# A change to a kernel

A Trainium2 kernel in raw Bass. Each change is traced through the code before it is run; then its result is given, and at the end why.

## The inputs

From the reference program:

~~~python
D_MODEL = 1024
BATCH = 1
SEQ = 128
DEPTH = 2
DEC_BATCH = 1
DEC_SEQ = 256
PAST_LEN = 128
GRID_W = 64
N_EVEN = (DEPTH + 1) // 2
N_ODD = DEPTH // 2
ROPE_THETA = 10000.0
Q_BLOCK = 128
EPS = 1e-6
DN_ALPHA = (2 * DEPTH) ** 0.25
DN_BETA = (8 * DEPTH) ** -0.25
H_A = 4
D_A = 64
H_B = 8
B_NOPE = 64
B_ROPE = 32
B_V = 64
B_QRANK = 256
B_KVRANK = 128
H_C = 8
G_C = 2
D_C = 64
H_D = 8
D_D = 64
NA_ROWS = 8
NA_COLS = 16
PEER_HEADS = 8
PEER_KEYS = 128
PEER_EXPERTS = PEER_KEYS * PEER_KEYS
PEER_DKEY = 256
PEER_TOPK = 16
PEER_CHUNK = 128
EVEN_SIZES = (H_A * 2 * D_A, H_A * 2 * D_A, H_A * 2 * D_A, B_QRANK, B_KVRANK, B_ROPE)
ODD_SIZES = (H_C * D_C, G_C * D_C, G_C * D_C, H_D * D_D, H_D * D_D, H_D * D_D)
EVEN_IN = 3 * H_A * 2 * D_A + B_QRANK + B_KVRANK + B_ROPE
ODD_IN = H_C * D_C + 2 * G_C * D_C + 3 * H_D * D_D
EVEN_MIX = H_A * 2 * D_A + H_B * B_V
ODD_MIX = H_C * D_C + H_D * D_D
kernel_name = 'hybrid_diffusion_prefix_step'
~~~

The reference program's inputs, by name, type and shape:

~~~text
x_prompt: float32 [1, 128, 1024]
x_sample: float32 [1, 256, 1024]
cache_a_k: float32 [1, 1, 128, 4, 2, 64]
cache_a_v: float32 [1, 1, 128, 4, 128]
cache_b_ckv: float32 [1, 1, 128, 128]
cache_b_kr: float32 [1, 1, 128, 32]
cache_c_k: float32 [1, 1, 128, 2, 64]
cache_c_v: float32 [1, 1, 128, 2, 64]
cache_d_k: float32 [1, 1, 128, 8, 64]
cache_d_v: float32 [1, 1, 128, 8, 64]
c: float32 [1, 1024]
c_ctx: float32 [1024]
w_mod: float32 [2, 1024, 6144]
b_mod: float32 [2, 6144]
ln1_g: float32 [2, 1024]
ln1_b: float32 [2, 1024]
ln2_g: float32 [2, 1024]
ln2_b: float32 [2, 1024]
ev_w_in: float32 [1, 1024, 1952]
ev_lam_q1: float32 [1, 64]
ev_lam_k1: float32 [1, 64]
ev_lam_q2: float32 [1, 64]
ev_lam_k2: float32 [1, 64]
ev_g_sub: float32 [1, 128]
ev_g_cq: float32 [1, 256]
ev_w_uq: float32 [1, 256, 768]
ev_g_ckv: float32 [1, 128]
ev_w_ukv: float32 [1, 128, 1024]
ev_w_out: float32 [1, 1024, 1024]
od_w_in: float32 [1, 1024, 2304]
od_g_qn: float32 [1, 64]
od_g_kn: float32 [1, 64]
od_rpb: float32 [1, 8, 15, 31]
od_w_out: float32 [1, 1024, 1024]
pk_w_q: float32 [2, 1024, 2048]
pk_k1: float32 [2, 128, 128]
pk_k2: float32 [2, 128, 128]
pk_u: float32 [2, 16384, 1024]
pk_v: float32 [2, 16384, 1024]
~~~

## The kernel

This version passes the check below. Parts that the changes do not touch are left out, as marked.

~~~python
from contextlib import ExitStack
import concourse.bass as bass
from concourse import mybir
F32 = mybir.dt.float32
U32 = mybir.dt.uint32
F32R = mybir.dt.float32r
F16 = mybir.dt.float16
ALU = mybir.AluOpType
ACT = mybir.ActivationFunctionType
AX = mybir.AxisListType
P = 128
D = 1024
KC = D // P
NT = 3
TOK = NT * P
LAYERS = 2
# ... lines 17 to 20 left out
RING = 4
# ... lines 22 to 24 left out
QUARTER = 32
PIECE = TOK // QUARTER
G_N = QUARTER * TOK
SPILL = 64
G_SCALE = 16384.0
IN_W = (1952, 2304)
# ... lines 31 to 33 left out
MOD_STAGES = {"mod_b": (4, 8), "mod_c": (12, 6), "mod_d": (18, 6)}
# ... lines 35 to 70 left out
Q_GL = 2 * G_N
Q_OA = Q_GL + 2 * TOK
OA_N = KEYS * PIECE // 2
OB_N = QUARTER * PIECE // 2
# ... lines 75 to 78 left out
ARENA = max(A_N, Q_IT + 2 * TOK)
A_GT, A_LN, A_DIAG, A_WORK = A_QT, A_KT, A_P, A_QT + 2 * D
Q_GT, Q_LN, Q_DIAG, Q_WORK = 3 * D, 5 * D, 7 * D, 8 * D
SIGNALS = {
    **dict.fromkeys(("h_turned",), [6, 6, 6, 6]),
# ... lines 84 to 90 stand in the diff
    **dict.fromkeys(("rows_ps",), [2, 2, 2, 2]),
    **dict.fromkeys(("g_ps", "g_ready", "oh_ready", "e2_ready", "gelu", "w_full", "w_hi", "w_ready"), [128, 128]),
    **dict.fromkeys(("s_ps", "qs_ready"), [16, 16]),
    **dict.fromkeys(("s_ready",), [12, 12]),
    **dict.fromkeys(("pr_evicted",), [12, 15]),
    **dict.fromkeys(("o_turned", "oT_hi", "oT_ready"), [6, 6]),
    **dict.fromkeys(("it_ready", "pick_ps"), [3, 3]),
    **dict.fromkeys(("picked", "tv_ready", "tv_exp"), [1, 1]),
}
def since(name, n):
    return sum(SIGNALS[name][:n])
def build(nc, a):
    ctx = ExitStack()
    with ctx:
        sems = {}
        def sem(name):
            if name not in sems:
                sems[name] = ctx.enter_context(nc.semaphore(name))
            return sems[name]
        def sb(name, n):
            return ctx.enter_context(nc.sbuf_tensor(name, [P, n], F32))
        ring = sb("ring", RING * 1024)
        arena = sb("arena", ARENA)
        X = sb("x", 3 * D)
        def sbr(name, n):
            return ctx.enter_context(nc.sbuf_tensor(name, [P, n], F32R))
        ring_hi, ring_lo = sbr("ring_hi", RING * 1024), sbr("ring_lo", RING * 1024)
# ... lines 118 to 120 left out
        const = sb("const", C_N)
        rows = sb("rows", R_N)
        mod = sb("mod", MODS * 2)
        bmod = sb("bmod", MODS)
        cT = sb("cT", 16)
        cs = sb("cs", 16)
# ... lines 127 to 132 stand in the diff
        rr = sb("rr", 24)
        lam = sb("lam", 6)
        ss = sb("ss", 32)
        ss2 = sb("ss2", 32)
        ps = ctx.enter_context(nc.psum_tensor("ps", [P, 8, 512], F32))
# ... lines 138 to 144 left out
        Xv = X[:, :].rearrange("p (t d) -> p t d", t=NT)
# ... lines 146 to 148 left out
        modv = mod[:, :].rearrange("p (c l j k) -> p l j k c", c=2, l=LAYERS, j=6)
        def gate_room(n):
            return ar(Q_GT if n % 2 else A_GT, 2 * D).rearrange("p (c d) -> p c d", c=2)
        def norm_room(n):
            return ar(Q_LN if n % 2 else A_LN, 2 * D)
        def diag_room(n, c):
            return work_room(n) if c == 0 else ar(Q_DIAG if n % 2 else A_DIAG, D)
        def work_room(n):
            return ar(Q_WORK if n % 2 else A_WORK, D)
        def f32(x):
            return x.bitcast(F32)
        slot = [ring[:, n * 1024:(n + 1) * 1024] for n in range(RING)]
        slot_hi = [ring_hi[:, n * 1024:(n + 1) * 1024] for n in range(RING)]
        slot_lo = [ring_lo[:, n * 1024:(n + 1) * 1024] for n in range(RING)]
        GL = ar(Q_GL, 2 * TOK).rearrange("p (s t) -> p s t", s=2)
# ... lines 164 to 186 left out
        for l in range(LAYERS):
            for stage, chunks in ((("in", l), 4 * -(-IN_W[l] // 512)),
                                  *((m, 4 * MOD_STAGES[m][1]) for m in (("mod_b", "mod_c"), ("mod_d",))[l]),
                                  (("out", l), 8), (("q", l), 16), (("uv", l), 2 * KEYS)):
                start[stage], size[stage] = total, chunks
                total += chunks
        def turn_of(c):
# ... lines 194 to 199 stand in the diff
            return sem(f"slot_hi{pos}")
        def lo_done(pos):
            return sem(f"slot_lo{pos}")
        def used(pos):
            return sem(f"slot_used{pos}")
        ROUNDS = SPILL // 2
        COND = (0, 1, 1)
# ... lines 207 to 245 left out
        gl_dram = nc.dram_tensor("gelu_half", (SPILL, P, TOK), F32, kind="Internal").ap()
# ... lines 247 to 250 left out
        def _(sp):
            def load(pos, src, turn):
                sp.wait_ge(lo_done(pos), turn)
                sp.dma_start(slot[pos], src).then_inc(loaded(pos), 16)
            def stream(stage, src):
                for c in range(src.shape[0]):
                    g = start[stage] + c
                    if g < RING:
                        sp.wait_ge(mod_used(g), MOD_FIRST)
                        sp.dma_start(slot[g], src[c]).then_inc(loaded(g), 16)
                    else:
                        load(g % RING, src[c], g // RING)
            for g in range(MOD_FIRST):
                for s in range(RING):
                    if g:
                        sp.wait_ge(mod_used(s), g)
                    sp.dma_start(slot[s], a["w_mod"][g * RING + s]).then_inc(loaded(s), 16)
            for l in range(LAYERS):
                stream(("in", l), a[f"w_in{l}"])
                if l:
                    sp.wait_ge(sem("skew"), 16)
                    for r in range(4):
                        for h in range(8):
# ... lines 274 to 277 left out
                            sp.dma_start(dst, src).then_inc(sem("bias_in"), 16)
                for stage in (("mod_b", "mod_c"), ("mod_d",))[l]:
                    first, groups = MOD_STAGES[stage]
                    stream(stage, a["w_mod"][RING * first:RING * (first + groups)])
# ... lines 282 to 284 left out
                b0 = start["uv", l] // RING
                groups = SPILL // 4
                def store(i, s):
                    sp.wait_ge(sem("gelu"), i * 4 + (since("gelu", l) + s + 1))
                    sp.dma_start(gl_dram[i * 4 + s], GL[:, s % 2, :]).then_inc(sem(f"gl_stored{s % 2}"), 16)
                def fetch(i, s):
                    sp.wait_ge(sem("w_ready"), i * 4 + (since("w_ready", l) + s + 1))
                    sp.dma_start(GL[:, s % 2, :], gl_dram[i * 4 + (s + 2)]).then_inc(sem(f"gl_loaded{s % 2}"), 16)
                for c in range(8):
                    load(c % 4, u[c], b0 + c // 4)
                with sp.Fori(0, groups - 2) as i:
# ... lines 296 to 308 stand in the diff
                        load(s, v[i * 4 + (8 + s)], i + (b0 + groups + 2))
                for s, src in enumerate((u[SPILL], u[SPILL + 1], v[SPILL], u[SPILL + 2])):
                    fetch(groups - 2, s)
                    load(s, src, b0 + 2 * groups)
                for s in range(2):
                    fetch(groups - 1, s)
                load(0, v[SPILL + 1], b0 + 2 * groups + 1)
                with sp.Fori(1, ROUNDS - 1) as i:
                    load(1, u[i * 2 + (SPILL + 1)], i + (b0 + 2 * groups))
                    load(2, v[i * 2 + SPILL], i + (b0 + 2 * groups))
                    load(3, u[i * 2 + (SPILL + 2)], i + (b0 + 2 * groups))
                    load(0, v[i * 2 + (SPILL + 1)], i + (b0 + 2 * groups + 1))
                for pos, src in ((1, u[KEYS - 1]), (2, v[KEYS - 2]), (3, v[KEYS - 1])):
                    load(pos, src, b0 + 2 * groups + ROUNDS - 1)
        @block.gpsimd
        def _(pool):
# ... lines 325 to 329 left out
            pool.dma_start(Xv, a["x"].rearrange("(t p) d -> p t d", p=P)).then_inc(sem("x_in"), 16)
# ... lines 331 to 335 left out
            def split(first, last):
                def four(t):
                    for s in range(RING):
                        pool.wait_ge(hi_done(s), t + 1)
                        pool.tensor_tensor(slot_lo[s], slot[s], f32(slot_hi[s]), ALU.subtract
                                           ).then_inc(lo_done(s), 1)
                first, last = first // RING, min(last, total) // RING
                if last - first > 4:
                    with pool.Fori(first, last) as t:
                        four(t)
                else:
                    for t in range(first, last):
                        four(t)
            def ahead(stage, first=0, last=None):
                split(start[stage] + first + RING, start[stage] + (size[stage] if last is None else last) + RING)
            def features(n):
                for t in range(NT):
                    pool.wait_ge(sem("xhi_act"), since("xhi_act", n) + t + 1)
                    r = slice(P * t, P * t + P)
                    pool.tensor_tensor(xl[:, 4:8, r], HF[:, 4:8, r], f32(xh[:, 4:8, r]), ALU.subtract
                                       ).then_inc(sem("xlo_pool"), 1)
# ... lines 357 to 362 stand in the diff
                features(n)
                pool.dma_start(TAB, a["table"]).then_inc(sem("table_in"), 16)
                if l == 0:
                    pool.dma_start(CA[:, 0, :], a["cache_a_k"]).then_inc(sem("cache0"), 16)
# ... lines 367 to 374 left out
                ahead(("in", l))
# ... lines 376 to 391 left out
                for stage in (("mod_b", "mod_c"), ("mod_d",))[l]:
                    ahead(stage)
                pool.wait_ge(sem(f"state{l}"), 64)
                pool.wait_ge(sem("o_ready"), since("o_ready", n + 1) + 24)
# ... lines 396 to 402 stand in the diff
                ahead(("uv", l), 0, late)
# ... lines 404 to 411 stand in the diff
        def _(pe):
            mm = pe.matmul
            pe.wait_ge(sem("silu_ready"), 1)
            csv = cs[:, :].rearrange("p (k c) -> p k c", k=KC)
            def parts(out, x, y, first, last, check=False):
                mm(out, x[0], y[0], start=first, stop=False, skip_group_check=check)
                mm(out, x[0], y[1], start=False, stop=False, skip_group_check=check)
                return mm(out, x[1], y[0], start=False, stop=last, skip_group_check=check)
# ... lines 420 to 428 left out
            def mod_chunk(stage, n):
                g, q = MOD_STAGES[stage][0] + n // 4, n % 4
                c = start[stage] + n
                pe.wait_ge(lo_done(c % RING), turn_of(c))
                if q == 0:
                    pe.wait_ge(sem("mod_rows"), g - 1)
                for k in range(2):
                    x = cs_parts[:, 4 * (2 * q + k):4 * (2 * q + k) + P]
                    r = slice(512 * k, 512 * k + 512)
                    mm(ps[:, 6 + g % 2, :], x, slot_hi[c % RING][:, r], start=(q == 0 and k == 0), stop=False)
                    ins = mm(ps[:, 6 + g % 2, :], x, slot_lo[c % RING][:, r], start=False, stop=(q == 3 and k == 1))
                ins.then_inc(used(c % RING), 1)
# ... lines 441 to 450 left out
            def turn(name, src, first_wait):
                for t in range(NT):
                    first_wait(t)
                    for q in range(2):
                        for k in range(4):
                            ins = pe.transpose(ps[:, 2 * t + q, P * k:P * k + P], src(t, P * (4 * q + k)), ident)
                        ins.then_inc(sem(name), 1)
# ... lines 458 to 461 left out
            def project(stage, width, columns, between=None):
                groups = (width + 511) // 512
# ... lines 464 to 472 left out
                for g in range(groups):
# ... lines 474 to 477 left out
                    if g < groups - 1:
                        for q in range(4):
                            pe.wait_ge(lo_done((c + q) % RING), turn_of(c + q))
# ... lines 481 to 486 left out
                            ins.then_inc(used((c + q) % RING), 1)
                    else:
                        for t in range(NT):
                            bank_free(t)
                            for q in range(4):
                                if t == 0:
                                    pe.wait_ge(lo_done((c + q) % RING), turn_of(c + q))
                                ins = share(g, q, t)
                                if t == NT - 1:
                                    ins.then_inc(used((c + q) % RING), 1)
# ... lines 497 to 503 left out
            def columns_of(pos, out):
# ... lines 505 to 508 left out
                ins.then_inc(used(pos), 1)
# ... lines 510 to 589 left out
            def retrieve(l):
                pe.wait_ge(sem("keys_in"), 16 * (l + 1))
                for c in range(17):
                    if c < 16:
                        g = start["q", l] + c
                        pe.wait_ge(lo_done(g % RING), turn_of(g))
# ... lines 596 to 616 left out
            def experts(l):
                b0 = start["uv", l] // RING
                groups = SPILL // 4
                at = {name: since(name, l) for name in ("gelu", "w_ready", "g_ps", "g_ready", "oh_ready")}
                def build(p, bank, free):
                    pe.wait_ge(sem("oh_ready"), p + (at["oh_ready"] + 1))
                    if free is not None:
                        pe.wait_ge(sem("g_ready"), p + (at["g_ready"] + free))
# ... lines 625 to 632 left out
                def hidden(pos, turn, bank, gelus):
                    pe.wait_ge(lo_done(pos), turn)
# ... lines 635 to 637 left out
                def outer(pos, turn, odd, ready, first=False, last=False):
                    pe.wait_ge(lo_done(pos), turn)
# ... lines 640 to 646 left out
                    ins.then_inc(used(pos), 1)
# ... lines 648 to 661 left out
                pe.wait_ge(sem("g_ready"), at["g_ready"] + QUARTER)
                pe.wait_ge(sem("gelu"), at["gelu"] + SPILL)
                def four(i, first):
                    for s in range(4):
                        build(i * 4 + (QUARTER + s), 7, 0)
                        outer(s, i + (b0 + groups + 1), s % 2, i * 4 + (at["w_ready"] + s + 1), first and s == 0)
                four(0, True)
                with pe.Fori(1, groups) as i:
                    four(i, False)
                b1 = b0 + 2 * groups
                hidden(0, b1 + 1, 6, None)
                def step(i, s, piece, last=False, gates=None):
                    j = i * 2 + s
                    if not last:
                        hidden(1 + 2 * s, i + (b1 + 1), 6, j + (at["gelu"] + SPILL + 1))
                    if piece:
                        build(j + 3 * QUARTER, 7, 0)
                    if gates is not None:
                        if gates == 0:
                            pe.wait_ge(sem("g_ready"), at["g_ready"] + 4 * QUARTER)
# ... lines 682 to 684 left out
                    if last:
                        outer(3, i + (b1 + 1), s, j + (at["w_ready"] + SPILL + 1), last=True)
                    else:
                        outer((2 + 2 * s) % 4, i + (b1 + 1 + s), s, j + (at["w_ready"] + SPILL + 1))
                with pe.Fori(0, ROUNDS // 2) as i:
                    for s in range(2):
                        step(i, s, True)
                with pe.Fori(ROUNDS // 2, ROUNDS - 2) as i:
                    for s in range(2):
                        step(i, s, False)
                for i in (ROUNDS - 2, ROUNDS - 1):
                    for s in range(2):
                        step(i, s, False, i == ROUNDS - 1 and s == 1, 2 * (i - ROUNDS + 2) + s)
            pe.wait_ge(sem("const_in"), 16)
# ... lines 699 to 705 stand in the diff
                if l == 0:
                    for m in range(4):
                        mod_chunk("mod_b", m)
                pe.wait_ge(sem("pr_evicted"), since("pr_evicted", l + 1))
                pe.wait_ge(sem(f"prep{l}"), 1)
# ... lines 711 to 722 left out
                turn("o_turned", lambda t, c: out_rows(l, t, c, P), lambda t: pe.wait_ge(sem("sub_normed"), t + 1) if l == 0 else None)
                mod_columns(l + 1)
                for q in range(2):
                    gate(n, 0, q, 6 + q)
                def second_gate():
                    for q in range(2):
                        pe.wait_ge(sem("gt_evicted"), since("gt_evicted", n) + q + 1)
# ... lines 730 to 736 stand in the diff
        @block.scalar
        def _(act):
            fn = act.activation
            act.wait_ge(sem("cT_in"), 16)
            fn(cs[:, :], cT[:, :], ACT.Exp, scale=-1.0).then_inc(sem("silu_exp"), 1)
            def mod_rows(g, rows):
                if g:
                    act.wait_ge(sem("mod_out"), 16 * g)
                fn(MROW[0:rows, :], ps[0:rows, 6 + g % 2, :], ACT.Copy).then_inc(sem("mod_rows"), 1)
# ... lines 746 to 759 left out
            fn(lam[:, 2:4], lam[:, 0:2], ACT.Exp).then_inc(sem("lam_exp"), 1)
            def high(pos, turn):
                act.wait_ge(loaded(pos), turn * 16 + 16 * MOD_FIRST)
                fn(slot_hi[pos], slot[pos], ACT.Copy).then_inc(hi_done(pos), 1)
            def done(c):
                act.wait_ge(used(c % RING), turn_of(c))
                if c + RING < total:
                    high(c % RING, turn_of(c + RING))
            def mod_done(stage, n):
                done(start[stage] + n)
                if n % 4 == 3:
                    mod_rows(MOD_STAGES[stage][0] + n // 4, 4)
            for s in range(RING):
                high(s, 1)
            def features(n):
                l, w = n // 2, n % 2
                act.wait_ge(sem("mod_ready"), (1, 2, 2, 3)[n])
                if n:
                    act.wait_ge(sem(f"state{(n - 1) // 2}"), 64)
                for t in range(NT):
                    r = slice(P * t, P * t + P)
                    act.wait_ge(sem("h_turned"), since("h_turned", n) + 2 * t + 2)
                    for k in range(4):
                        ins = fn(HF[:, 4 + k, r], ps[:, 2 * t + 1, P * k:P * k + P], ACT.Identity,
                                 scale=modv[:, l, 3 * w + 1, 4 + k, COND[t]:COND[t] + 1],
                                 bias=modv[:, l, 3 * w, 4 + k, COND[t]:COND[t] + 1])
                    ins.then_inc(sem("h_act"), 1)
                    act.wait_ge(sem("h_act"), since("h_act", n) + t + 1)
                    fn(xh[:, 4:8, r], HF[:, 4:8, r], ACT.Copy).then_inc(sem("xhi_act"), 1)
            def gate_row(n, m, bank):
                act.wait_ge(sem("gt_ps"), since("gt_ps", n) + m + 1)
                fn(gate_room(n)[:, m // 2, 512 * (m % 2):512 * (m % 2) + 512], ps[:, bank, :], ACT.Copy
                   ).then_inc(sem("gt_evicted"), 1)
            def attention(l, g, mods=None):
                d, nk, kmap, scale = group(l, g)
                for n in range(1, 8 + nk, 2):
                    act.wait_ge(sem("qk_ps"), since("qk_ps", 2 * l + g) + n + 1)
                    if n < 8:
                        fn(QT[0:d, n, :], ps[0:d, 6 + n % 2, 0:TOK], ACT.Copy).then_inc(sem("qkT_act"), 1)
                    else:
                        fn(KT[0:d, n - 8, :], ps[0:d, 6 + n % 2, :], ACT.Copy).then_inc(sem("qkT_act"), 1)
                N = len(JOBS)
                biased = l == 1 and g == 1
                for i in range(N + 2):
# ... lines 804 to 813 left out
                    if i >= 2:
# ... lines 815 to 820 left out
                        fn(PT[:, m % 2, 0:kn], ps[:, 2 + m % 2, 0:kn], ACT.Copy).then_inc(sem("pT_ready"), 1)
                    if mods and 1 <= i <= N:
                        mod_done(mods[0], mods[1] + i - 1)
            def root(dst, src, scale, wait, done, pieces=1):
                act.wait_ge(sem(wait), pieces)
                fn(dst, src, ACT.Sqrt, scale=scale, bias=epsc).then_inc(sem(done), 1)
            def queries(l):
                for c in range(17):
                    if c < 16:
                        g = start["q", l] + c
                        act.wait_ge(used(g % RING), turn_of(g))
                        if c >= 2:
                            act.wait_ge(sem("s_ps"), since("s_ps", l) + c - 1)
                        fn(ar(Q_QS, 2 * TOK)[:, TOK * (c % 2):TOK * (c % 2) + TOK], ps[:, 6 + c % 2, 0:TOK],
                           ACT.Copy).then_inc(sem("qs_ready"), 1)
                        done(g)
                    if c >= 1 and c % 4 == 0:
                        cg = c // 4 - 1
                        act.wait_ge(sem("s_ps"), since("s_ps", l) + 4 * cg + 4)
                        for t in range(NT):
                            o = Q_S + t * 2048 + 512 * cg
                            fn(ar(o, 512), ps[:, t + 3 * (cg % 2), :], ACT.Copy
                               ).then_inc(sem("s_ready"), 1)
            def experts(l):
                b0 = start["uv", l] // RING
                groups = SPILL // 4
                b1 = b0 + 2 * groups
                at = {name: since(name, l) for name in ("gelu", "w_ready", "g_ps", "g_ready")}
                def gelu(pos, turn, bank, s):
                    act.wait_ge(used(pos), turn)
                    fn(GL[:, s, :], ps[:, bank, 0:TOK], ACT.Gelu).then_inc(sem("gelu"), 1)
                def part(p, bank, half, col):
                    act.wait_ge(sem("g_ps"), p + (at["g_ps"] + 1))
                    gv = ar(G_N * half, G_N).rearrange("p (e t) -> p e t", e=QUARTER)
                    fn(gv[:, :, bass.ds(col, PIECE)],
                       ps[:, bank, 0:PIECE * QUARTER].rearrange("p (t e) -> p e t", t=PIECE), ACT.Copy
                       ).then_inc(sem("g_ready"), 1)
                def early(i, s, piece=False, first=False):
                    if not first:
                        act.wait_ge(sem(f"gl_stored{s % 2}"), i * 32 + (16 * (s // 2) + 8 * SPILL * l))
# ... lines 861 to 870 left out
                fn(ar(Q_TV, 384), ar(Q_TV, 384), ACT.Exp).then_inc(sem("tv_exp"), 1)
# ... lines 872 to 882 left out
                for quarter in range(2):
                    if quarter:
                        act.wait_ge(sem("w_ready"), at["w_ready"] + QUARTER)
                    with act.Fori(quarter * groups // 2, (quarter + 1) * groups // 2) as i:
                        for s in range(4):
                            part(i * 4 + (QUARTER + s), 7, 1 - quarter,
                                 i * (4 * PIECE) + PIECE * (s - QUARTER * quarter))
                            act.wait_ge(used(s), i + (b0 + groups + 1))
                            high(s, i + (b0 + groups + 2))
                act.wait_ge(sem("w_ready"), at["w_ready"] + SPILL - 1)
                gelu(0, b1 + 1, 6, 0)
                high(0, b1 + 2)
                def step(i, s, piece, last=False, gates=None):
                    j = i * 2 + s
                    more = not (l == LAYERS - 1 and gates is not None)
                    if not last:
                        act.wait_ge(sem("w_ready"), j + (at["w_ready"] + SPILL))
# ... lines 900 to 902 left out
                    if piece:
                        part(j + 3 * QUARTER, 7, 1, i * (2 * PIECE) + PIECE * s)
                    if gates is not None:
                        gate_row(2 * l + 1, gates, 7)
                    pos = 3 if last else (2 + 2 * s) % 4
                    act.wait_ge(used(pos), i + (b1 + 1 + (0 if last else s)))
                    if more or gates < 1:
                        high(pos, i + (b1 + 2 + (0 if last else s)))
                act.wait_ge(sem("w_ready"), at["w_ready"] + 2 * QUARTER)
                with act.Fori(0, ROUNDS // 2) as i:
                    for s in range(2):
                        step(i, s, True)
                with act.Fori(ROUNDS // 2, ROUNDS - 2) as i:
                    for s in range(2):
                        step(i, s, False)
                for i in (ROUNDS - 2, ROUNDS - 1):
# ... lines 919 to 924 stand in the diff
                for g in range((IN_W[l] + 511) // 512):
                    w = min(512, IN_W[l] - 512 * g)
                    last = g == (IN_W[l] + 511) // 512 - 1
                    if not last:
                        for q in range(4):
                            done(start["in", l] + 4 * g + q)
                    for t in range(NT):
# ... lines 932 to 941 stand in the diff
                    root(ss2[:, 0:3], ss[:, 0:3], 1 / 256, "cq_ss", "cq_root")
                    root(ss2[:, 3:6], ss[:, 3:6], 1 / 128, "ckv_ss", "ckv_root")
                    for m in range(4):
                        mod_done("mod_b", m)
                    for k in range(2):
                        act.wait_ge(sem("c_ps"), k + 1)
                        fn(cqT[:, TOK * k:TOK * k + TOK], ps[:, k, 0:TOK], ACT.Copy).then_inc(sem("cT_ready"), 1)
                    act.wait_ge(sem("c_ps"), 3)
                    fn(ckvT[:, :], ps[:, 2, :], ACT.Copy).then_inc(sem("cT_ready"), 1)
                    m = 0
                    for t in range(NT):
                        for q in range(2):
                            act.wait_ge(sem("up_ps"), m + 1)
                            w = 512 - 256 * q
                            fn(QR[:, t, 512 * q:512 * q + w], ps[:, 4 + m % 4, 0:w], ACT.Copy
                               ).then_inc(sem("up_ready"), 1)
                            m += 1
                    for b in range(4):
                        for q in range(2):
                            act.wait_ge(sem("up_ps"), m + 1)
                            kv = ps[:, 4 + m % 4, :].rearrange("p (h j n) -> p h j n", h=4, j=2)
                            fn(KR[:, b, 4 * q:4 * q + 4, 0:64], kv[:, :, 0, :], ACT.Copy)
                            fn(VR[:, b, 256 * q:256 * q + 256].rearrange("p (h n) -> p h n", h=4), kv[:, :, 1, :],
# ... lines 965 to 974 left out
                for b in range(6):
                    act.wait_ge(sem("o_turned"), since("o_turned", l) + b + 1)
                    t, q = b // 2, b % 2
                    fn(xh[:, 4 * q:4 * q + 4, P * t:P * t + P], ps[:, b, :].rearrange("p (k n) -> p k n", k=4),
# ... lines 979 to 999 stand in the diff
            def link(ins):
                linked[0] += 1
                ins.then_inc(sem("dve_link"), 1)
                dve.wait_ge(sem("dve_link"), linked[0])
            tt, ts, stt = dve.tensor_tensor, dve.tensor_scalar, dve.scalar_tensor_tensor
            dve.memset(lam[:, 5:6], EPS).then_inc(sem("eps_set"), 1)
            dve.wait_ge(sem("silu_exp"), 1)
            link(ts(cs[:, :], cs[:, :], 1.0, None, ALU.add))
            link(dve.reciprocal(cs[:, :], cs[:, :]))
            tt(cs[:, :], cs[:, :], cT[:, :], ALU.mult).then_inc(sem("silu_ready"), 1)
# ... lines 1010 to 1015 left out
            link(tt(csp[:, :, 1, :], csv, f32(csp[:, :, 0, :]), ALU.subtract))
            dve.wait_ge(sem("small_in"), 48)
            for j in range(2):
                link(tt(ar(A_TMP + 64 * j, 64), lq(2 * j), lq(2 * j + 1), ALU.mult))
            dve.tensor_reduce(lam[:, 0:2], ar(A_TMP, 128).rearrange("p (j n) -> p j n", j=2), AX.X, ALU.add
                              ).then_inc(sem("lam_dots"), 1)
            def mod_columns(b):
# ... lines 1023 to 1025 left out
                link(tt(mv3[:, :, m0:m0 + m], ps[:, 7, 0:2 * m].rearrange("p (c m) -> p c m", c=2),
                        bmod[:, m0:m0 + m].unsqueeze(1).to_broadcast([P, 2, m]), ALU.add))
                for at in range(KC, MODS, 3 * KC):
                    if m0 <= at < m0 + m:
                        ins = ts(mv3[:, :, at:at + KC], mv3[:, :, at:at + KC], 1.0, None, ALU.add)
# ... lines 1031 to 1034 left out
            link(tt(lam[:, 4:5], lam[:, 3:4], lam[:, 2:3], ALU.subtract))
            link(ts(lam[:, 4:5], lam[:, 4:5], -LAM_INIT, None, ALU.add))
            link(ts(rows[:, R_SUB:R_SUB + 128], rows[:, R_SUB:R_SUB + 128], 1.0 - LAM_INIT, None, ALU.mult))
            def features(n):
                l, w = n // 2, n % 2
                if n:
                    dve.wait_ge(sem(f"state{(n - 1) // 2}"), 64)
                for t in range(NT):
                    r = slice(P * t, P * t + P)
                    dve.wait_ge(sem("h_turned"), since("h_turned", n) + 2 * t + 1)
                    for k in range(4):
                        ins = ts(HF[:, k, r], ps[:, 2 * t, P * k:P * k + P],
                                 modv[:, l, 3 * w + 1, k, COND[t]:COND[t] + 1],
                                 modv[:, l, 3 * w, k, COND[t]:COND[t] + 1], ALU.mult, ALU.add)
                    link(ins)
                    link(dve.tensor_copy(xh[:, 0:4, r], HF[:, 0:4, r]))
                    tt(xl[:, 0:4, r], HF[:, 0:4, r], f32(xh[:, 0:4, r]), ALU.subtract).then_inc(sem("xlo_dve"), 1)
            def diagonals(n):
                l, w = n // 2, n % 2
                for c in range(2):
                    tt(diag_room(n, c).rearrange("p (k n) -> p k n", k=KC),
                       ident.unsqueeze(1).to_broadcast([P, KC, P]),
                       modv[:, l, 3 * w + 2, :, c:c + 1].to_broadcast([P, KC, P]), ALU.mult
                       ).then_inc(sem("diag"), 1)
            def out_columns(l):
                for b in range(6):
# ... lines 1061 to 1063 left out
                    tt(xl[:, 4 * q:4 * q + 4, r], ps[:, b, :].rearrange("p (k n) -> p k n", k=4),
                       f32(xh[:, 4 * q:4 * q + 4, r]), ALU.subtract).then_inc(sem("oT_ready"), 1)
            def norm(n):
# ... lines 1067 to 1070 left out
                lnv = norm_room(n).rearrange("p (j d) -> p j d", j=2)
                def residual(t):
                    if n % 2:
                        dve.wait_ge(used(3), turn_of(start["uv", n // 2] + 2 * KEYS - 1))
                    else:
                        c = start["out", n // 2]
                        if t == 0:
                            dve.wait_ge(used((c + 3) % RING), turn_of(c + 3))
                        if t < NT - 1:
                            dve.wait_ge(sem("rows_ps"), since("rows_ps", n + 1) + t + 1)
                        else:
                            dve.wait_ge(used((c + 7) % RING), turn_of(c + 7))
                    for q in range(2):
                        ins = tt(tmp[:, 512 * q:512 * q + 512], ps[:, t + 3 * q, :],
                                 gtv[:, COND[t], 512 * q:512 * q + 512], ALU.mult)
                    link(ins)
                    link(stt(Xv[:, t, :], Xv[:, t, :], ALPHA, tmp, ALU.mult, ALU.add))
                    for q in range(2):
# ... lines 1089 to 1107 stand in the diff
                def over(v):
                    return v.unsqueeze(1).to_broadcast([P, heads, v.shape[-1]])
                tt(tmp[:, :, 0:half], x[:, :, half:2 * half], over(sinv[:, 0:half]), ALU.mult)
                link(tt(tmp[:, :, half:2 * half], x[:, :, 0:half], over(sinv[:, half:2 * half]), ALU.mult))
                link(tt(x, x, over(cosv), ALU.mult))
                ins = tt(x, x, tmp, ALU.add)
                if done:
                    ins.then_inc(sem(done), 1)
# ... lines 1116 to 1119 left out
            def prep0():
# ... lines 1121 to 1126 left out
                for at, w, off, r, name in ((1536, 256, 0, R_CQ, "cq"), (1792, 128, 3, R_CKV, "ckv")):
                    x = PR[:, :, at:at + w]
                    tmp = TMP[:, 0:3 * w].rearrange("p (t n) -> p t n", t=NT)
                    link(tt(tmp, x, x, ALU.mult))
                    dve.tensor_reduce(ss[:, off:off + 3], tmp, AX.X, ALU.add).then_inc(sem(f"{name}_ss"), 1)
                    dve.wait_ge(sem(f"{name}_ss"), 1)
                for at, w, off, r, name in ((1536, 256, 0, R_CQ, "cq"), (1792, 128, 3, R_CKV, "ckv")):
# ... lines 1134 to 1136 left out
                    link(tt(x, x, ss2[:, off:off + 3].unsqueeze(2).to_broadcast([P, NT, w]), ALU.mult))
                    tt(x, x, rows[:, r:r + w].unsqueeze(1).to_broadcast([P, NT, w]), ALU.mult
# ... lines 1139 to 1147 left out
            def prep1():
# ... lines 1149 to 1154 left out
                dve.tensor_reduce(sv, tmp, AX.X, ALU.add).then_inc(sem("c_ss"), 1)
# ... lines 1156 to 1171 left out
            def attention(l, g):
                d, nk, kmap, scale = group(l, g)
# ... lines 1174 to 1188 left out
                for i in range(N + 3):
# ... lines 1190 to 1210 left out
                    if m >= 0:
# ... lines 1212 to 1219 left out
                        if subtracted:
                            stt(dst, src, rr[:, m:m + 1], dst, ALU.mult, ALU.add).then_inc(sem("o_ready"), 1)
                        else:
                            ts(dst, src, rr[:, m:m + 1], None, ALU.mult).then_inc(sem("o_ready"), 1)
            def sub_norm():
                dve.wait_ge(sem("o_ready"), since("o_ready", 0) + 24)
                for t in range(NT):
# ... lines 1227 to 1229 left out
                    dve.tensor_reduce(ss[:, 4 * t:4 * t + 4], tmp, AX.X, ALU.add).then_inc(sem("sub_ss"), 1)
# ... lines 1231 to 1238 left out
            def retrieve(l):
# ... lines 1240 to 1298 left out
                tt(ar(Q_ID + 768, 384).rearrange("p (m n) -> p m n", n=TOPK), Tf,
                   ss2[:, 0:24].unsqueeze(2).to_broadcast([P, 24, TOPK]), ALU.mult).then_inc(sem("picked"), 1)
            def experts(l):
                b0 = start["uv", l] // RING
                groups = SPILL // 4
                b1 = b0 + 2 * groups
# ... lines 1305 to 1307 left out
                tt(IT16[:, 3, :], ar(Q_W32, TOK), IT16[:, 2, :], ALU.subtract).then_inc(sem("weights_split"), 1)
                dve.wait_ge(sem("weights_split"), l + 1)
                def one_hots(p, quarter, col, first=False):
# ... lines 1311 to 1313 left out
                    ob = ar(Q_OB, 2 * OB_N).bitcast(F16).rearrange("p (j e t) -> p j e t", j=2,
                                                                                      e=QUARTER)
                    e2 = ar(Q_E2, OB_N).bitcast(F16).rearrange("p (e t) -> p e t", e=QUARTER)
                    if not first:
                        dve.wait_ge(sem("oh_ready"), p + at["oh_ready"])
                    tt(e2, it(1, QUARTER), IOT[:, QUARTER * quarter:QUARTER * quarter + QUARTER, :], ALU.is_equal
# ... lines 1320 to 1322 left out
                    tt(oa, it(0, KEYS), IOT[:, :, :], ALU.is_equal)
                    dve.wait_ge(sem("e2_ready"), p + (at["e2_ready"] + 1))
                    tt(ob[:, 0], e2, it(2, QUARTER), ALU.mult)
                    tt(ob[:, 1], e2, it(3, QUARTER), ALU.mult).then_inc(sem("oh_ready"), 1)
                def product(e, s, odd, half, col, pos, turn):
                    w = GL[:, s, :]
                    stt(w, w, 1.0 / G_SCALE, ar(G_N * half, G_N)[:, bass.ds(col, TOK)], ALU.mult, ALU.mult
                        ).then_inc(sem("w_full"), 1)
                    dve.wait_ge(used(pos), turn)
# ... lines 1332 to 1334 left out
                    dve.wait_ge(sem("w_hi"), e + (at["w_hi"] + 1))
                    tt(lo, w, f32(hi), ALU.subtract).then_inc(sem("w_ready"), 1)
                for s in range(4):
                    one_hots(s, 0, PIECE * s, s == 0)
# ... lines 1339 to 1352 stand in the diff
                                    (s + 2) % 4, i + (b0 + groups + (s >= 2)))
                def step(i, s, quarter, col):
                    j = i * 2 + s
                    if quarter == 2:
                        one_hots(j + 3 * QUARTER, 3, i * (2 * PIECE) + PIECE * s)
                    dve.wait_ge(sem("gelu"), j + (at["gelu"] + SPILL + 1))
                    product(j + SPILL, s, s, quarter % 2, col, 2 - 2 * s, i + (b1 + s))
                for quarter in (2, 3):
                    dve.wait_ge(sem("g_ready"), since("g_ready", l) + (quarter + 1) * QUARTER)
                    if quarter == 3:
                        diagonals(2 * l + 1)
                    with dve.Fori((quarter - 2) * ROUNDS // 2, (quarter - 1) * ROUNDS // 2) as i:
                        for s in range(2):
                            step(i, s, quarter, i * (2 * TOK) + TOK * (s - QUARTER * (quarter - 2)))
            for l in range(LAYERS):
                n = 2 * l
                features(n)
# ... lines 1370 to 1380 left out
                features(n + 1)
                retrieve(l)
                experts(l)
# ... lines 1384 to 1463 left out
~~~

## The check

Each version is built for the chip and then run in the instruction-level simulator with its race detector on. The run must end, and the outputs must be finite and agree with the reference within bounds. A version can fail by a data race, a semaphore race, a deadlock, NaN or inf, wrong values, a read of memory that it has not written, or a refusal by the build. The simulator fills memory that was never written with NaN and refuses most reads of bytes that still belong to an earlier tile. The race detector takes semaphore waits and drains, with what follows from them, as order. Queue order serves between TensorE's matmuls and transposes, except in the row-tile case below; on another engine it does not order a compute instruction's write after an earlier compute instruction's read, whatever the distance. It also counts as data races, when nothing orders them, two engines on one PSUM bank and 32-partition quadrant, reads included; two matmuls from different row tiles of one tiling mode into one bank and quadrant; and two Pool instructions in which different Q7 cores both read or both write the same 16 partitions, the cores being counted from each operand's start partition. A wait on an engine's compute instruction covers its earlier compute instructions. Most reads of SBUF or PSUM bytes last written under another tensor's name are refused, padding included.

## Change 1, to the kernel above

~~~diff
--- before.py
+++ after.py
@@ -84,7 +84,7 @@
     **dict.fromkeys(("diag",), [2, 2, 2, 2]),
     **dict.fromkeys(("gt_ps", "gt_evicted"), [4, 4, 4, 4]),
     **dict.fromkeys(("h_act", "xhi_act", "xlo_dve", "xlo_pool"), [3, 3, 3, 3]),
-    **dict.fromkeys(("var", "std"), [3, 3, 3, 3]),
+    **dict.fromkeys(("var", "std", "factors", "centred", "scaled"), [3, 3, 3, 3]),
     **dict.fromkeys(("qk_ps",), [16, 16, 10, 16]),
     **dict.fromkeys(("qkT_dve", "qkT_act"), [8, 8, 5, 8]),
     **dict.fromkeys(("sc_ps", "p_ready", "pT_ready", "pT_ps", "o_ps", "o_ready", "mx"), [24, 24, 24, 24]),
@@ -127,6 +127,7 @@
         stat = sb("stat", 3 * 12)
         mv = sb("mv", 6)
         rstd = sb("rstd", 3)
+        nmean = sb("nmean", 3)
         nm = sb("nm", 24)
         nms = sb("nms", 24)
         rs = sb("rs", 24)
@@ -194,6 +195,11 @@
             return c // RING + 1
         def loaded(pos):
             return sem(f"slot_loaded{pos}")
+        def wait_x(engine, n, t):
+            if t < NT - 1:
+                engine.wait_ge(sem(f"x_ready{n}"), t + 1)
+            else:
+                engine.wait_ge(sem("x_last"), n)
         def mod_used(pos):
             return sem(f"mod_used{pos}")
         def hi_done(pos):
@@ -296,13 +302,16 @@
                     for s in range(4):
                         store(i, s)
                         load(s, u[i * 4 + (8 + s)], i + (b0 + 2))
-                with sp.Fori(groups - 2, groups) as i:
+                def first_fetch(s):
+                    sp.wait_ge(sem(f"gl_stored{s}"), 8 * SPILL * (l + 1))
+                    sp.dma_start(GL[:, s, :], gl_dram[s]).then_inc(sem(f"gl_loaded{s}"), 16)
+                for i in range(groups - 2, groups):
                     for s in range(4):
+                        if i == groups - 1 and s == 3:
+                            first_fetch(0)
                         store(i, s)
                         load(s, v[i * 4 + (8 + s - SPILL)], i + (b0 + 2))
-                for s in range(2):
-                    sp.wait_ge(sem(f"gl_stored{s}"), 8 * SPILL * (l + 1))
-                    sp.dma_start(GL[:, s, :], gl_dram[s]).then_inc(sem(f"gl_loaded{s}"), 16)
+                first_fetch(1)
                 with sp.Fori(0, groups - 2) as i:
                     for s in range(4):
                         fetch(i, s)
@@ -357,6 +366,11 @@
             def norm_rows(n):
                 pool.dma_start(norm_room(n), a["ln"][n:n + 1, :].rearrange("a n -> (a n)").partition_broadcast(P)
                                ).then_inc(sem("ln_in"), 16)
+            def norm_bias(n):
+                for t in range(NT - 1):
+                    pool.wait_ge(sem("scaled"), since("scaled", n) + t + 1)
+                    pool.tensor_tensor(Xv[:, t, :], Xv[:, t, :], norm_room(n)[:, D:2 * D], ALU.add
+                                       ).then_inc(sem(f"x_ready{n + 1}"), 1)
             split(0, RING)
             for l in range(LAYERS):
                 n = 2 * l
@@ -396,7 +410,9 @@
                 norm_rows(n)
                 pool.dma_start(ktab[:, :].rearrange("p (j n) -> p j n", j=2),
                                a["keys"][l]).then_inc(sem("keys_in"), 16)
-                ahead(("out", l))
+                ahead(("out", l), 0, 4)
+                norm_bias(n)
+                ahead(("out", l), 4)
                 features(n + 1)
                 ahead(("q", l))
                 late = 2 * SPILL + SPILL + 8
@@ -404,8 +420,9 @@
                 pool.wait_ge(sem("w_ready"), since("w_ready", l) + 3 * QUARTER)
                 norm_rows(n + 1)
                 ahead(("uv", l), late)
+                norm_bias(n + 1)
             for t in range(NT):
-                pool.wait_ge(sem("x_ready4"), t + 1)
+                wait_x(pool, 2 * LAYERS, t)
                 store(a["y"][P * t:P * t + P, :], Xv[:, t, :], "y_out")
             pool.wait_ge(sem("y_out"), 16 * NT)
         @block.tensor
@@ -699,7 +716,7 @@
             for l in range(LAYERS):
                 n = 2 * l
                 turn("h_turned", lambda t, c: Xv[:, t, c:c + P], lambda t: pe.wait_ge(sem("x_in"), 16) if l == 0 else
-                     pe.wait_ge(sem(f"x_ready{n}"), t + 1))
+                     wait_x(pe, n, t))
                 if l == 0:
                     mod_columns(0)
                 project(("in", l), IN_W[l], lambda t: wait_h(n, t))
@@ -730,7 +747,7 @@
                         gate(n, 1, q, 6 + q)
                 project(("out", l), D, lambda t: pe.wait_ge(sem("oT_ready"), since("oT_ready", l) + 2 * t + 2),
                         second_gate)
-                turn("h_turned", lambda t, c: Xv[:, t, c:c + P], lambda t: pe.wait_ge(sem(f"x_ready{n + 1}"), t + 1))
+                turn("h_turned", lambda t, c: Xv[:, t, c:c + P], lambda t: wait_x(pe, n + 1, t))
                 wait_h(n + 1)
                 retrieve(l)
                 experts(l)
@@ -919,6 +936,14 @@
                     for s in range(2):
                         step(i, s, False, i == ROUNDS - 1 and s == 1, 2 * (i - ROUNDS + 2) + s)
             epsc = lam[:, 5:6]
+            def deviation(n, t):
+                act.wait_ge(sem("var"), since("var", n) + t + 1)
+                fn(rstd[:, t:t + 1], mv[:, 2 * t + 1:2 * t + 2], ACT.Sqrt, bias=epsc).then_inc(sem("std"), 1)
+            def normalize(n, t):
+                deviation(n, t)
+                act.wait_ge(sem("factors"), since("factors", n) + t + 1)
+                fn(Xv[:, t, :], Xv[:, t, :], ACT.Identity, scale=rstd[:, t:t + 1], bias=nmean[:, t:t + 1]
+                   ).then_inc(sem("centred"), 1)
             for l in range(LAYERS):
                 n = 2 * l
                 features(n)
@@ -932,10 +957,13 @@
                         if last and t < NT - 1:
                             act.wait_ge(sem("rows_ps"), since("rows_ps", n) + t + 1)
                         elif last:
-                            for q in range(4):
-                                done(start["in", l] + 4 * g + q)
+                            c = start["in", l] + 4 * g + 3
+                            act.wait_ge(used(c % RING), turn_of(c))
                         fn(PR[:, t, 512 * g:512 * g + w], ps[:, t + 3 * (g % 2), 0:w], ACT.Copy
                            ).then_inc(sem("pr_evicted"), 1)
+                    if last:
+                        for q in range(4):
+                            done(start["in", l] + 4 * g + q)
                     if l and g == 2:
                         root(ss2[:, 0:30], ss[:, 0:30], 1 / 64, "c_ss", "c_root")
                 if l == 0:
@@ -979,21 +1007,20 @@
                        ACT.Copy).then_inc(sem("oT_hi"), 1)
                 for m in range(2):
                     gate_row(n, m, 6 + m)
-                for c in range(8):
+                for c in range(4):
                     done(start["out", l] + c)
-                    if c == 3:
-                        for m in range(2):
-                            gate_row(n, 2 + m, 6 + m)
-                for w in range(2):
-                    m = n + w
-                    if w:
-                        features(m)
-                        queries(l)
-                        experts(l)
-                    for t in range(NT):
-                        act.wait_ge(sem("var"), since("var", m) + t + 1)
-                        fn(rstd[:, t:t + 1], mv[:, 2 * t + 1:2 * t + 2], ACT.Sqrt, bias=epsc
-                           ).then_inc(sem("std"), 1)
+                for m in range(2):
+                    gate_row(n, 2 + m, 6 + m)
+                for t in range(NT):
+                    if t == NT - 1:
+                        for c in range(4, 8):
+                            done(start["out", l] + c)
+                    normalize(n, t)
+                features(n + 1)
+                queries(l)
+                experts(l)
+                for t in range(NT):
+                    normalize(n + 1, t)
         @block.vector
         def _(dve):
             linked = [0]
@@ -1089,19 +1116,25 @@
                         ins = dve.bn_stats(stat[:, 12 * t + 6 * q:12 * t + 6 * q + 6], Xv[:, t, 512 * q:512 * q + 512])
                     link(ins)
                     dve.bn_aggr(mv[:, 2 * t:2 * t + 2], stat[:, 12 * t:12 * t + 12]).then_inc(sem("var"), 1)
-                def scaled(t):
+                def factors(t):
                     dve.wait_ge(sem("std"), since("std", n) + t + 1)
                     link(dve.reciprocal(rstd[:, t:t + 1], rstd[:, t:t + 1]))
-                    link(ts(Xv[:, t, :], Xv[:, t, :], mv[:, 2 * t:2 * t + 1], rstd[:, t:t + 1],
-                            ALU.subtract, ALU.mult))
-                    link(tt(Xv[:, t, :], Xv[:, t, :], lnv[:, 0, :], ALU.mult))
-                    tt(Xv[:, t, :], Xv[:, t, :], lnv[:, 1, :], ALU.add).then_inc(sem(f"x_ready{n + 1}"), 1)
+                    stt(nmean[:, t:t + 1], mv[:, 2 * t:2 * t + 1], -1.0, rstd[:, t:t + 1], ALU.mult, ALU.mult
+                        ).then_inc(sem("factors"), 1)
+                def gain(t):
+                    dve.wait_ge(sem("centred"), since("centred", n) + t + 1)
+                    tt(Xv[:, t, :], Xv[:, t, :], lnv[:, 0, :], ALU.mult).then_inc(sem("scaled"), 1)
                 residual(0)
+                factors(0)
                 residual(1)
-                scaled(0)
+                gain(0)
+                factors(1)
                 residual(2)
-                scaled(1)
-                scaled(2)
+                gain(1)
+                factors(2)
+                gain(2)
+                dve.wait_ge(sem("scaled"), since("scaled", n) + NT)
+                tt(Xv[:, 2, :], Xv[:, 2, :], lnv[:, 1, :], ALU.add).then_inc(sem("x_last"), 1)
             TMP = ar(A_TMP, 2048)
             def rope(x, heads, half, cosv, sinv, done=None):
                 tmp = TMP[:, 0:heads * 2 * half].rearrange("p (h n) -> p h n", h=heads)
@@ -1339,14 +1372,13 @@
                 with dve.Fori(1, groups // 2) as i:
                     for s in range(4):
                         one_hots(i * 4 + s, 0, i * (4 * PIECE) + PIECE * s)
-                dve.wait_ge(sem("g_ready"), since("g_ready", l) + QUARTER)
                 for quarter in range(2):
-                    if quarter:
-                        dve.wait_ge(sem("g_ready"), since("g_ready", l) + 2 * QUARTER)
                     with dve.Fori(quarter * groups // 2, (quarter + 1) * groups // 2) as i:
                         for s in range(4):
                             one_hots(i * 4 + (QUARTER + s), quarter + 1,
                                      i * (4 * PIECE) + PIECE * (s - QUARTER * quarter))
+                            if s == 0:
+                                dve.wait_ge(sem("g_ready"), since("g_ready", l) + (quarter + 1) * QUARTER)
                             dve.wait_ge(sem(f"gl_loaded{s % 2}"), i * 32 + (16 * (s // 2 + 1) + 8 * SPILL * l))
                             product(i * 4 + s, s % 2, s % 2, quarter,
                                     i * (4 * TOK) + TOK * (s - QUARTER * quarter),
~~~

### Trace

1. The diff, hunk by hunk.
 - SIGNALS: `factors`, `centred`, `scaled`, three per norm.
 - SBUF: new `nmean`, [P,3] fp32.
 - `wait_x`: `x_ready{n}` for t=0,1 and `x_last >= n` for t=2.
 - SP: the last two store groups become a Python loop; `first_fetch(0)` moves ahead of the store of half 63.
 - Pool: `norm_bias` adds the bias for t=0,1; `ahead(("out", l))` is cut in two around it.
 - PE and final stores: waits become `wait_x`.
 - ACT: `normalize` writes X in place; the last `pr_evicted` copy now precedes `done`; `done` of out chunks 4..7 moves behind `normalize(1)`.
 - DVE: `scaled` becomes `factors` and `gain`, plus the bias for t=2.
 - DVE experts: the `g_ready` wait moves behind the first `one_hots`.

2. SP. SPILL=64 and groups=16, so i=14,15. `v[i * 4 + (8 + s - SPILL)]` gives v[0] at i=14, s=0 and v[7] at i=15, s=3, as before. `first_fetch(0)` waits `gl_stored0 >= 512(l+1)`. Even stores number 32 per layer, 32·16=512, the last being half 62 at i=15, s=2, already issued. Could the early fetch hit live data in GL slot 0? Half 62 was its last tenant and its full DMA count has arrived; the Trainium skill's DMA page says only the full count means the data has landed. gl_dram[0] was stored earlier under the same cumulative count. Half 63 uses slot 1, and `first_fetch(1)` follows its store. The next `gl_loaded0` DMA needs `w_ready`, which follows DVE's wait on the first. The wait needs nothing issued later, so no cycle arises.

3. DVE experts. Quarter 0: `one_hots(32)` runs, then `g_ready >= 32`, then product 0 reads half 0. Parts 0..31 need only one-hots 0..31, so the wait can be met. Quarter 1, i=8: `one_hots(64)`, wait for 64, product 32 reads half 1, filled by parts 32..63. Later trips repeat a met wait. Did the removed wait protect the one-hot buffers? e2 is guarded by `oh_ready` at p. The reuse of oa/ob against PE is in omitted lines 1320 to 1322; trips p=33..63 already ran with no fresh `g_ready` wait between them, so the guard has to be inside `one_hots`, and p=32 uses the same code. ACT still waits `w_ready >= QUARTER` before refilling half 0.

4. X through one norm, tile 0. DVE residual writes X, `link`, bn_stats with `link`, bn_aggr increments `var`. ACT waits `var`, writes rstd, increments `std`. DVE waits `std`, reciprocal under `link`, then `stt(nmean...)` gives (mean·-1)·rstd, increments `factors`. ACT waits it and forms x·rstd + nmean, which is (x-mean)·rstd. `centred` leads to `gain`, `scaled` leads to the Pool add, and that raises `x_ready{n+1}`. Each handover has a wait. Tile 2: gain increments `scaled`; DVE waits since+3, adds, increments `x_last`. All bytes of nmean[t] are written before ACT reads them. Operands are fp32 SBUF [P,1] or rows, legal for each engine.

5. Reuse across norms. rstd[t] is rewritten by ACT after its own earlier read in `normalize`: that read raises `centred`, DVE waits it, and later `var` returns to ACT. mv and nmean close by `factors`, then `centred` back to DVE. X in the next residual follows PE results that waited on `x_ready` and `x_last`.

6. Counts. norm(n) runs for n=0..3. `x_ready{n+1}` reaches 2 and `x_last` reaches n+1. PE `wait_x(pe, n, t)` asks 1, 2, then n; the final Pool asks `x_ready4` 1, 2 and `x_last` 4. Every printed user of tile 2 changed. A hidden wait for `x_ready` at 3 would hang, but no printed line shows one.

7. Pool reading the ln rows. Who orders the `ln_in` DMA before this read? DVE must await it for gain (the wait is in omitted lines), and `scaled` carries that on. Who overwrites the room next? For odd n it is 5D..7D. Pool's table DMA comes after `features`, which needs `xhi_act` 3, hence `h_turned` 6, hence both bias adds and `x_last`. HF for tile 0 may be written while bias tile 1 is read; but in the passing version HF tile 0 followed `x_ready >= 1` while lnv was still being read for tile 2, so an overlap would already have raced.

8. PSUM. residual(t) reads banks t and t+3; `turn` writes 2t and 2t+1. Tile 0 writes 0,1 after `x_ready` 1, thus after gain(0), issued behind residual(1), which read 1,4. The Trainium skill says VectorE queues are strict FIFO, and a wait on gain(0) covers its earlier instructions under the check. Tile 1 writes 2,3 after gain(1), behind residual(2), which read 2,5. Tile 2 writes 4,5 later still.

9. Cycles at the even norm. PE's out projection needs lo of chunks 0..7. `ahead(("out", l), 0, 4)` splits the four chunks 4..7, whose highs come from ACT `done(0..3)`. Pool then blocks on `scaled` 2, needing gain(1), residual(2), `used` of chunk 7, and ACT `normalize(1)`. ACT reaches that after gate rows; factors(1) needs residual(1) and gain(0), with `rows_ps` 2 from PE, and the `std` that `normalize(1)` raises before it waits for `factors`. ACT's `done(4..7)` then feeds chunks 8..11, split by Pool afterwards. PE's use of 4..7 needs none of those. No loop.

10. Odd norm: the last highs are issued in experts before `normalize`; Pool's `ahead(("uv", l), late)` finishes before `norm_bias(n + 1)`. PE's next turn waits for it and Pool's next `features` comes after. No loop here either.

11. Input projection. ACT waits `used` for chunk 4g+3, incremented by the last matmul of t=2, covering the whole accumulation. The copy precedes the highs; PE reaches its last group without those highs, and they follow unconditionally. For l=0 the mod_b matmuls only start later.

12. Space grows by 12 bytes a partition plus padding; four semaphore names are added. Neither total can be formed from the printed lines.

13. Weighing. Nothing certain fails. The riskiest new access is Pool's in-place add on X with the ln bias; it is closed by `scaled` before it and `x_ready`, with `wait_x`, after it. The remaining doubt is in omitted lines: a wait for `x_ready` at 3, or the one-hot guard. The forecast is that it passes.

Verdict before the run: it passes the check (chance of passing: 84 in 100).

### Result

The version passed the check.

## Why change 1 passed

A near version failed with a semaphore race:

~~~text
SemaphoreRace: DVE (I-11656) increments semaphore 140:x_ready1 from 2 to 3 and is not ordered after PE (I-2969)'s wait for it >= 1, which can be met by Pool (I-1132) (incremented it to 1) and also by this update: on hardware the wait may pass after either.
~~~

From that version to this one:

~~~diff
--- before.py
+++ after.py
@@ -196,4 +196,9 @@
         def loaded(pos):
             return sem(f"slot_loaded{pos}")
+        def wait_x(engine, n, t):
+            if t < NT - 1:
+                engine.wait_ge(sem(f"x_ready{n}"), t + 1)
+            else:
+                engine.wait_ge(sem("x_last"), n)
         def mod_used(pos):
             return sem(f"mod_used{pos}")
@@ -418,5 +423,5 @@
                 norm_bias(n + 1)
             for t in range(NT):
-                pool.wait_ge(sem("x_ready4"), t + 1)
+                wait_x(pool, 2 * LAYERS, t)
                 store(a["y"][P * t:P * t + P, :], Xv[:, t, :], "y_out")
             pool.wait_ge(sem("y_out"), 16 * NT)
@@ -712,5 +717,5 @@
                 n = 2 * l
                 turn("h_turned", lambda t, c: Xv[:, t, c:c + P], lambda t: pe.wait_ge(sem("x_in"), 16) if l == 0 else
-                     pe.wait_ge(sem(f"x_ready{n}"), t + 1))
+                     wait_x(pe, n, t))
                 if l == 0:
                     mod_columns(0)
@@ -743,5 +748,5 @@
                 project(("out", l), D, lambda t: pe.wait_ge(sem("oT_ready"), since("oT_ready", l) + 2 * t + 2),
                         second_gate)
-                turn("h_turned", lambda t, c: Xv[:, t, c:c + P], lambda t: pe.wait_ge(sem(f"x_ready{n + 1}"), t + 1))
+                turn("h_turned", lambda t, c: Xv[:, t, c:c + P], lambda t: wait_x(pe, n + 1, t))
                 wait_h(n + 1)
                 retrieve(l)
@@ -1130,5 +1135,5 @@
                 gain(2)
                 dve.wait_ge(sem("scaled"), since("scaled", n) + NT)
-                tt(Xv[:, 2, :], Xv[:, 2, :], lnv[:, 1, :], ALU.add).then_inc(sem(f"x_ready{n + 1}"), 1)
+                tt(Xv[:, 2, :], Xv[:, 2, :], lnv[:, 1, :], ALU.add).then_inc(sem("x_last"), 1)
             TMP = ar(A_TMP, 2048)
             def rope(x, heads, half, cosv, sinv, done=None):
~~~

Two engines now finish tiles of one norm. Pool's `norm_bias` raises `x_ready{n+1}` for tiles 0 and 1, and DVE adds the bias of tile 2 itself. DVE's last add waits only for `scaled`, which DVE increments, so nothing orders it after Pool's two adds or after PE's first wait.

In the near version that add also raised `x_ready{n + 1}`. The message names the result: DVE's increment of `x_ready1` from 2 to 3 is not ordered after PE's wait for >= 1, which Pool's increment was meant to meet. In another timing DVE's increment could arrive first, and PE could transpose tile 0 before Pool had added its bias.

This version gives DVE's add `x_last`, and `wait_x` sends every printed wait for tile 2 there. Pool is then the only printed incrementer of `x_ready1` to `x_ready4`, in tile order, and DVE the only one of `x_last`, which grows by one a norm. The next increment of `x_last` follows PE work that came after the earlier wait. The deciding rule, that an unordered increment must not be able to meet a wait in place of the increment meant to meet it, comes from the message. The value arithmetic is in the code.

On a chip. No chip run of this version is shown, and a pass in the simulator leaves that open.

The trace in hindsight. The forecast was right. Steps 4 and 6 carry it: the handovers, and the split of counts, `x_ready{n+1}` to 2 and `x_last` to n+1. Neither asks whether Pool and DVE could increment one semaphore out of order, which is why `x_last` exists; step 13 names `wait_x` without that reason.

Step 3 rested on left-out lines for the one-hot buffers, step 7 for the `ln_in` wait and on a guess that an overlap "would already have raced", and step 6 left a hidden wait for `x_ready` at 3 open. The pass settles these for the simulator, along with the unformed totals of step 12.

To carry over. When a change hands part of a counted sequence to a second engine, check for each wait which increments could meet it; if nothing orders the two engines' increments, a correct total does not show which tile is ready.
